# A change to a kernel

A Trainium2 kernel in Tile for eight cores. Each change is traced through the code before it is run; then its result is given, and at the end why.

## The inputs

From the reference program:

~~~python
D_MODEL = 1024
BATCH = 1
SEQ = 512
DEPTH = 2
N_EVEN = (DEPTH + 1) // 2
N_ODD = DEPTH // 2
EPS = 1e-6
GLA_HEADS = 4
GLA_DK = 64
GLA_DV = 128
GLA_RANK = 16
GLA_TAU = 16.0
GLA_CHUNK = 64
GLA_QK = GLA_HEADS * GLA_DK
GLA_V = GLA_HEADS * GLA_DV
SWA_HEADS = 8
SWA_KV_HEADS = 2
SWA_HEAD_DIM = 64
SWA_GROUP = SWA_HEADS // SWA_KV_HEADS
WINDOW = 128
SWA_BLOCK = 128
SWA_Q = SWA_HEADS * SWA_HEAD_DIM
SWA_KV = SWA_KV_HEADS * SWA_HEAD_DIM
N_BUCKETS = 32
MAX_DISTANCE = 128
IN_SPLITS = (GLA_QK, GLA_QK, GLA_V, GLA_V, GLA_RANK, SWA_Q, SWA_KV, SWA_KV)
IN_COLS = GLA_QK + GLA_QK + GLA_V + GLA_V + GLA_RANK + SWA_Q + SWA_KV + SWA_KV
MIX_OUT = GLA_V + SWA_Q
POOL_WINDOWS = (2, 4, 8, 16)
POOL_GROUP = D_MODEL // 4
D_FF = 4 * D_MODEL
kernel_name = "hybrid_gla_swa_pool_adaln"
_drawn_inputs = setup_float32
def setup_float32(seed: int = 0) -> dict:
    key = jax.random.key(0)
    ks = jax.random.split(key, 17)
    f32 = jnp.float32
    nrm = lambda k, s: jax.random.normal(k, s, f32)
    return {
        "x": nrm(ks[0], (BATCH, SEQ, D_MODEL)),
        "c": nrm(ks[1], (BATCH, D_MODEL)),
        "norm_w": 1.0 + 0.05 * nrm(ks[2], (DEPTH, 2, D_MODEL)),
        "ada_w": nrm(ks[3], (DEPTH, 2, D_MODEL, 3 * D_MODEL)) * (0.5 * D_MODEL ** -0.5),
        "ada_b": 0.01 * nrm(ks[4], (DEPTH, 2, 3 * D_MODEL)),
        "attn_w_in": nrm(ks[5], (N_EVEN, D_MODEL, IN_COLS)) * D_MODEL ** -0.5,
        "gla_w_gate": nrm(ks[6], (N_EVEN, GLA_RANK, GLA_QK)) * GLA_RANK ** -0.5,
        "gla_b_gate": 0.1 * nrm(ks[7], (N_EVEN, GLA_QK)),
        "gla_norm_w": 1.0 + 0.05 * nrm(ks[8], (N_EVEN, GLA_DV)),
        "attn_sinks": 0.5 * nrm(ks[9], (N_EVEN, SWA_HEADS)),
        "attn_w_out": nrm(ks[10], (N_EVEN, MIX_OUT, D_MODEL)) * MIX_OUT ** -0.5,
        "rel_bias": 0.5 * nrm(ks[11], (N_BUCKETS, SWA_HEADS)),
        "pool_w": nrm(ks[12], (N_ODD, 4, POOL_GROUP, POOL_GROUP)) * POOL_GROUP ** -0.5,
        "pool_scale": 1.0 + 0.1 * nrm(ks[13], (N_ODD, D_MODEL)),
        "mlp_w1": nrm(ks[14], (DEPTH, D_MODEL, D_FF)) * D_MODEL ** -0.5,
        "mlp_w2": nrm(ks[15], (DEPTH, D_FF, D_MODEL)) * D_FF ** -0.5,
        "final_norm_w": 1.0 + 0.05 * nrm(ks[16], (D_MODEL,)),
    }
def setup_float32(seed=0):
    import zlib
    import numpy as np
    out = dict(_drawn_inputs(seed))
    spreads = {}
    factors = {'gla_b_gate': 7.136,
     'gla_norm_w': 7.063,
     'attn_sinks': 8.0,
     'rel_bias': 2.931,
     'pool_scale': 3.237}
    for name, (base, spread) in spreads.items():
        noise = np.random.default_rng([zlib.crc32(name.encode()), seed]).standard_normal(out[name].shape)
        drawn = base * np.exp(spread * noise) if base else spread * noise
        out[name] = __import__('jax').numpy.asarray(drawn.astype(out[name].dtype))
    for name, factor in factors.items():
        out[name] = (out[name] * factor).astype(out[name].dtype)
    return out
def setup_inputs():
    return {k: jnp.asarray(v).astype(jnp.bfloat16) for k, v in setup_float32(0).items()}
~~~

## The kernel

This version passes the check below.

~~~python
import numpy as np
import ml_dtypes
import concourse.bass as bass
from concourse import mybir
A = mybir.AluOpType
AF = mybir.ActivationFunctionType
AX = mybir.AxisListType
BF = mybir.dt.bfloat16
F32 = mybir.dt.float32
U16 = mybir.dt.uint16
ALL = [list(range(8))]
EIGHT = ("core_a", "core_b", "hbm")
NH = 2
T = 256
NB = 2
NCH = 4
TS = 32
HALO = 16
W = TS + HALO
EPS = 1e-6
NEG = -1e30
def input_shard_spec():
    return {
        "ada_w": (None, None, None, EIGHT),
        "ada_b": (None, None, EIGHT),
        "attn_sinks": (None, EIGHT),
        "rel_bias": (None, EIGHT),
        "attn_w_out": (None, None, EIGHT),
        "mlp_w1": (None, None, EIGHT),
        "mlp_w2": (None, EIGHT, None),
    }
def _t5_bucket(dist):
    d = np.maximum(dist, 1).astype(np.float64)
    large = 16 + (np.log(d / 16) / np.log(128 / 16) * 16).astype(np.int32)
    large = np.minimum(large, 31)
    return np.where(dist < 16, dist, large).astype(np.int32)
def _tables():
    tab = np.zeros((128, 712), np.float32)
    idn, oh, msk = tab[:, 0:128], tab[0:33, 128:512], tab[:, 512:712]
    idn[:] = np.eye(128)
    msk[:, 192:200] = (np.arange(8)[None, :] == np.arange(128)[:, None] // 16)
    j = np.arange(128)[:, None] % 64
    msk[:, 0:64] = (np.arange(64)[None, :] >= j)
    msk[:, 64:192] = np.eye(128)[::-1]
    m = np.arange(384)
    dist = 255 - m
    ok = (dist >= 0) & (dist < 128)
    bk = _t5_bucket(np.maximum(dist, 0))
    oh[0:32] = (bk[None, :] == np.arange(32)[:, None]) & ok[None, :]
    oh[32] = np.where(ok, 0.0, NEG)
    cnt = np.ones((8 * NH, 8 * TS), np.float32)
    for hf in range(NH):
        for r in range(8):
            t = hf * T + r * TS + np.arange(TS)
            for c in range(8):
                w = 2 << (c // 2)
                cnt[hf * 8 + r, c * TS:(c + 1) * TS] = -1.0 / np.minimum(t + 1, w)
    b = ml_dtypes.bfloat16
    return tab.astype(b), cnt.astype(b)
def kernel(tc, ins, outs):
    nc = tc.nc
    out = outs[0]
    pid = nc.partition_id()
    V, S, G, PE, SP = nc.vector, nc.scalar, nc.gpsimd, nc.tensor, nc.sync
    tab_np, cnt_np = _tables()
    tab_d = nc.inline_tensor(tab_np, name="const_tab")
    cnt_d = nc.inline_tensor(cnt_np, name="cnt_tab")
    ET = mybir.EngineType
    with tc.manual_schedule(engines={ET.PE, ET.Activation, ET.DVE}), \
            tc.sbuf_pool(name="sb", bufs=1) as sb, tc.sbuf_pool(name="wk", bufs=2) as wk, \
            tc.psum_pool(name="pa", bufs=2) as pa, tc.psum_pool(name="ps", bufs=6) as ps:
        def bank(shape, dt=F32, name="bank"):
            return ps.tile(shape, dt, name=name, tag="bank")
        def accb(shape, name):
            return pa.tile(shape, F32, name=name, tag="acc")
        def tl(shape, dt, name, tag=None):
            return sb.tile(shape, dt, name=name, tag=tag or name)
        share = {"L1": "lg", "rs1": "og", "x4": "pr", "fin": "osq", "xq4": "xq", "x3b": "U"}
        def wt(shape, dt, name):
            return wk.tile(shape, dt, name=name, tag=share.get(name, name))
        def after(inst, dep):
            if dep is not None:
                tc.add_manual_dep(inst.ins, dep.ins.name, mybir.DependencyInfo(mybir.DependencyClass.Sync, mybir.DependencyReason.DATA), reason="pace")
            return inst
        def ld(dst, src, dep=None, q=None):
            return after((q or SP).dma_start(out=dst, in_=src), dep)
        def col(ap):
            return ap.rearrange("(p o) -> p o", o=1)
        S.preload_act_table_set("natural_log_exp_and_others")
        c_sb = tl([128, 8], BF, "c_sb")
        ld(c_sb[:], ins["c"][0, :].rearrange("(p k) -> p k", p=128))
        tab = tl([128, 712], BF, "tab")
        ident, oh, msk = tab[:, 0:128], tab[0:33, 128:512], tab[:, 512:712]
        h64 = (pid // 2) * 64
        wg = tl([128, 64], BF, "wg")
        ld(wg[:], ins["gla_w_gate"][0, :, bass.ds(h64, 64)].unsqueeze(0).to_broadcast([8, 16, 64]), q=S)
        vec = tl([44, 128], BF, "vec")
        ld(vec[32:44, :], ins["ada_b"].rearrange("l s (j p) -> (l s j) p", p=128), q=S)
        ld(vec[0:32, :], ins["norm_w"].rearrange("l s (k p) -> (l s k) p", p=128), q=S)
        xs = tl([128, 4, 1024], BF, "xs", "bigA")
        xv = ins["x"][0].rearrange("(n p) d -> p n d", p=128)
        ld(xs[:, 0:2], xv[:, 0:2])
        ada0 = tl([128, 8, 384], BF, "ada0", "ada0")
        ld(ada0[:], ins["ada_w"][0, 0].rearrange("(p k) n -> p k n", p=128))
        ld(tab[:], tab_d[:, :])
        wv = ins["attn_w_in"][0].rearrange("(k p) n -> p k n", p=128)
        h64 = (pid // 2) * 64
        wlr = tl([128, 8, 16], BF, "wlr")
        ld(wlr[:], wv[:, :, 1536:1552])
        Win = tl([128, 8, 9, 64], BF, "Win", "bigD")
        for n in (2, 3):
            ld(xs[:, n], xv[:, n])
        rel = tl([33, 1], BF, "rel")
        V.memset(rel[32:33, :], 1.0)
        ld(rel[0:32, :], ins["rel_bias"][:, :], q=S)
        mask = msk[:, 0:64].bitcast(U16)
        flip = msk[:, 64:192]
        bd = tl([128, 8, 64], BF, "bd")
        G.tensor_tensor(out=bd[:], in0=wg[:].unsqueeze(1).to_broadcast([128, 8, 64]), in1=msk[:, 192:200].unsqueeze(2).to_broadcast([128, 8, 64]), op=A.mult)
        bg = tl([128, 1], BF, "bg")
        V.memset(bg[:], 0.0)
        ld(bg[0:64, :], col(ins["gla_b_gate"][0, bass.ds(h64, 64)]), q=G)
        epst = tl([128, 1], F32, "epst")
        V.memset(epst[:], EPS)
        ones1 = tl([128, 128], BF, "ones1")
        V.memset(ones1[:], 1.0)
        ones_dv = tl([128, 128], BF, "ones_dv")
        V.memset(ones_dv[:], 1.0 / 128)
        ones_d = tl([128, 128], BF, "ones_d")
        V.memset(ones_d[:], 1.0 / 1024)
        reset = tl([64, 512], F32, "reset")
        V.memset(reset[:], 1.0)
        V.memset(reset[:].rearrange("p (n c) -> p n c", c=64)[:, :, 0:1], 0.0)
        zero = tl([128, 128], BF, "zero")
        V.memset(zero[:], 0.0)
        bandA = tl([128, 2, 256], BF, "bandA")
        V.memset(bandA[:, 0, 0:128], NEG)
        def warm(n, early=False):
            wb = bank([128, 512], name="warm")
            for _ in range(n):
                if early:
                    PE.matmul(wb[:], lhsT=ones1[:], rhs=ones1[:].unsqueeze(1).to_broadcast([128, 4, 128]), start=True, stop=True)
                else:
                    PE.matmul(wb[:], lhsT=ident, rhs=tab[:, 0:512], start=True, stop=True)
        def allgather(dst, src, pat, stream):
            with tc.collective(replica_groups=ALL, shared_outs=[dst], sems=1, stream=stream) as cc:
                n = cc.remote_dma_broadcast_einops(dst, src, remote_sem=cc.sems[0], repeat=pat)
                cc.wait_inc(cc.sems[0], n, acquire=[dst])
        ce = tl([128, 8], F32, "ce")
        S.activation(out=ce[:], in_=c_sb[:], func=AF.Exp, scale=-1.0)
        cd = tl([128, 8], F32, "cd")
        V.tensor_scalar(out=cd[:], in0=ce[:], scalar1=1.0, scalar2=None, op0=A.add)
        V.reciprocal(out=cd[:], in_=cd[:])
        sc = tl([128, 8], BF, "sc")
        V.tensor_tensor(out=sc[:], in0=cd[:], in1=c_sb[:], op=A.mult)
        vecT = None
        def load_vecT():
            nonlocal vecT
            vecT_p = bank([128, 44], BF, "vecT_p")
            PE.transpose(vecT_p[:], vec[:], ident[0:44, 0:44])
            vecT = tl([128, 60], F32, "vecT")
            V.tensor_copy(vecT[:, 0:44], vecT_p[:])
        mods = [None] * 4
        Avec = [None] * 4
        ada123 = tl([128, 3, 8, 384], BF, "ada123", "ada123")
        ada = [ada0[:]] + [ada123[:, i] for i in range(3)]
        def gemv(idx, name, now=True):
            n = len(idx)
            p = accb([128, 3 * n], "gemv_p") if False else bank([128, 3 * n], F32, "gemv_p")
            for a, i in enumerate(idx):
                for j in range(3):
                    for k in range(8):
                        PE.matmul(p[:, 3 * a + j:3 * a + j + 1], lhsT=ada[i][:, k, j * 128:(j + 1) * 128],
                                  rhs=sc[:, k:k + 1], start=(k == 0), stop=(k == 7))
            snd = tl([128, 3 * n], F32, "snd" + name)
            rcv = tl([128, 8, 3 * n], F32, "rcv" + name)
            def send():
                dep = V.tensor_tensor(out=snd[:], in0=p[:], in1=vecT[:, 32 + 3 * idx[0]:32 + 3 * idx[0] + 3 * n], op=A.add)
                allgather(rcv[:], snd[:], "R p f -> S p R f", "m")
                return dep
            def finish():
                for a, i in enumerate(idx):
                    m = tl([128, 24], F32, f"mod{i}")
                    V.tensor_copy(m[:].rearrange("p (r j) -> p r j", j=3), rcv[:, :, 3 * a:3 * a + 3])
                    mods[i] = m
                    av = tl([128, 8], F32, f"A{i}")
                    V.scalar_tensor_tensor(out=av[:], in0=m[:, 8:16], scalar=1.0, in1=vecT[:, 8 * i:8 * i + 8], op0=A.add, op1=A.mult)
                    Avec[i] = av
            return (send() if now else send), finish
        ssq = tl([128, 4], F32, "ssq")
        rst0 = tl([128, 4], F32, "rst0")
        bst = tl([128, 2, 2, 6], F32, "bst")
        lst0 = tl([128, 4], F32, "lst0")
        xn = tl([128, 4, 1024], BF, "xn", "bigB")
        xT = [None] * 2
        warm(8, True)
        ext = tl([1, 384], BF, "ext")
        band_ld = lambda: ld(bandA[:, 1, :], bass.AP(ext.tensor, ext[:].offset, [list(ext[:].ap[0]), [1, 128], [1, 256]]), q=G)
        def stats_dve(n2, q):
            b = (1, 2)[n2]
            V.bn_stats(out=bst[:, n2, q, :], in_=xs[:, b, q * 512:(q + 1) * 512])
            if q == 1:
                mv = tl([128, 2], F32, f"mv{n2}")
                V.bn_aggr(out=mv[:], in_=bst[:, n2])
                V.scalar_tensor_tensor(out=ssq[:, b:b + 1], in0=mv[:, 0:1], scalar=mv[:, 0:1], in1=mv[:, 1:2], op0=A.mult, op1=A.add)
        def stats_act(n2):
            a = (0, 3)[n2]
            junk = tl([128, 1024], BF, "junk", "sg")
            S.activation(out=junk[:], in_=xs[:, a, :], func=AF.Square, scale=1.0 / 32, accum_out=ssq[:, a:a + 1])
        def rstd(n2):
            sl = slice(2 * n2, 2 * n2 + 2)
            S.activation(out=lst0[:, sl], in_=ssq[:, sl], func=AF.Ln, bias=epst[:, 0:1])
            S.activation(out=rst0[:, sl], in_=lst0[:, sl], func=AF.Exp, scale=-0.5)
        def norm0(n2, ns=(0, 1)):
            for n in [2 * n2 + i for i in ns]:
                V.tensor_scalar(out=xn[:, n, :], in0=xs[:, n, :], scalar1=rst0[:, n:n + 1], scalar2=None, op0=A.mult)
        def norm(n2, n):
            if xT[n2] is None:
                b0, b1 = [bank([128, 4, 256], BF, "xT_p") for _ in range(2)]
                b2 = bank([128, 1, 256], BF, "xT_p") if n2 == 0 else b1[:, 3:4]
                xT[n2] = [b0[:, k] for k in range(4)] + [b1[:, k] for k in range(3)] + [b2[:, 0]]
            for k in range(8):
                PE.transpose(xT[n2][k][:, (n % 2) * 128:(n % 2) * 128 + 128], xn[:, n, k * 128:(k + 1) * 128], ident)
        def evac(n2, dve, act):
            ts = slice(n2 * T, n2 * T + T)
            for k in dve:
                V.tensor_scalar(out=hT[:, k, ts], in0=xT[n2][k], scalar1=Avec[0][:, k:k + 1], scalar2=mods[0][:, k:k + 1], op0=A.mult, op1=A.add)
            for k in act:
                S.activation(out=hT[:, k, ts], in_=xT[n2][k], func=AF.Identity, scale=Avec[0][:, k:k + 1], bias=mods[0][:, k:k + 1])
        stats_act(0)
        stats_dve(0, 0)
        stats_dve(0, 1)
        rstd(0)
        warm(4, True)
        gemv0, mod0_finish = gemv([0], "a", False)
        load_vecT()
        dep0 = gemv0()
        norm0(0)
        wl_p = bank([128, 128], BF, "wlrT_p")
        PE.transpose(wl_p[:], wlr[:].rearrange("p k r -> p (k r)"), ident)
        ep = bank([1, 384], F32, "ext_p")
        PE.matmul(ep[:], lhsT=rel[:], rhs=oh, start=True, stop=True)
        wlrT = tl([128, 128], BF, "wlrT")
        S.copy(wlrT[:], wl_p[:])
        S.copy(ext[:], ep[:])
        band_ld()
        norm(0, 0)
        wp = bank([128, 8, 64], F32, "wp")
        PE.matmul(wp[:], lhsT=wlrT[:], rhs=bd[:], start=True, stop=True)
        S.copy(Win[:, :, 7, :], wp[:])
        norm(0, 1)
        warm(3)
        oth = pid + 1 - (pid % 2) * 2
        for blk, off in ((8, pid * 64 + 1024), (2, h64 + 256), (3, (pid // 4) * 64 + 2064), (0, h64), (1, pid * 64 + 1552),
                         (4, oth * 64 + 512), (5, pid * 64 + 512), (6, (pid // 4) * 64 + 2192)):
            ld(Win[:, :, blk, :], wv[:, :, bass.ds(off, 64)], dep0)
        gnw = tl([128, 1], BF, "gnw")
        ld(gnw[64:128, :], col(ins["gla_norm_w"][0, bass.ds((pid % 2) * 64, 64)]), q=G)
        sink = tl([128, 1], BF, "sink")
        ld(sink[:], ins["attn_sinks"][0:1, 0:1].to_broadcast([128, 1]), q=G)
        vec2 = tl([16, 128], BF, "vec2")
        ld(vec2[0:8, :], ins["final_norm_w"].rearrange("(k p) -> k p", p=128), q=G)
        ld(vec2[8:16, :], ins["pool_scale"][0].rearrange("(k p) -> k p", p=128), q=G)
        wout = tl([128, 8, 128], BF, "wout")
        wov = ins["attn_w_out"][0]
        def ld_ada(i, dep):
            ld(ada[i], ins["ada_w"][i // 2, i % 2].rearrange("(p k) n -> p k n", p=128), dep)
        w1 = [tl([128, 8, 512], BF, f"w1_{l}") for l in range(2)]
        w2 = [tl([128, 4, 1024], BF, f"w2_{l}") for l in range(2)]
        def ld_w1(l, dep, ks=range(8)):
            k = slice(ks[0], ks[-1] + 1)
            ld(w1[l][:, k, :], ins["mlp_w1"][l].rearrange("(k p) n -> p k n", p=128)[:, k, :], dep)
        def ld_w2(l, dep, ms=range(4)):
            m = slice(ms[0], ms[-1] + 1)
            ld(w2[l][:, m, :], ins["mlp_w2"][l].rearrange("(m p) n -> p m n", p=128)[:, m, :], dep)
        ld_ada(1, dep0)
        ld(wout[64:128, :, :], wov[0:512, :].rearrange("(r p) n -> p r n", p=64), dep0)
        ld(wout[0:64, :, :], wov[512:1024, :].rearrange("(r p) n -> p r n", p=64), dep0)
        ld_w1(0, dep0)
        pw = tl([128, 4, 2, 256], BF, "pw")
        ic = tl([128, NH, 8, TS], BF, "ic")
        xo = tl([128, 4, 128], BF, "xo")
        G.tensor_copy(xo[:], xs[:, :, bass.ds(pid * 128, 128)])
        hT = tl([128, 8, 512], BF, "hT", "bigC")
        mod0_finish()
        stats_dve(1, 0)
        evac(0, (0, 1, 2, 3, 7), (4, 5, 6))
        stats_act(1)
        stats_dve(1, 1)
        bgf = tl([128, 1], F32, "bgf")
        G.tensor_copy(bgf[:], bg[:])
        G.tensor_copy(bandA[:, 0, 128:256], bandA[:, 1, 128:256])
        skT = tl([128, 128 + 512], BF, "skT")
        Vt = tl([128, 4, 192], BF, "Vt")
        Z = tl([64, 8, 128], F32, "Zst", "Z")
        stb = tl([64, 8, 128], BF, "stbt", "stb")
        aT = tl([128, 4, 128], BF, "aT")
        G.memset(aT[:], 0.0)
        XT1 = tl([128, 8, HALO + 512], BF, "XT1")
        G.memset(XT1[:, :, 0:HALO], 0.0)
        Uall = tl([128, NH, 8, T], BF, "Uall", "bigE")
        xres = tl([128, 512], BF, "xres")
        gnf = tl([128, 1], F32, "gnf")
        sinkf = tl([128, 1], F32, "sinkf")
        G.tensor_copy(sinkf[:], sink[:])
        G.tensor_copy(gnf[64:128, :], gnw[64:128, :])
        sps = [accb([128, 2, 256], "s_p") for _ in range(2)]
        ab = tl([128, 512], F32, "abt", "ab")
        mn = tl([128, 512], F32, "mn")
        ls = tl([128, 512], F32, "ls")
        sq = tl([128, 512], BF, "sq")
        bs, eb, enb = tl([64, 512], F32, "bs"), tl([64, 512], F32, "eb"), tl([64, 512], F32, "enb")
        qt, kt = tl([64, 512], BF, "qt"), tl([64, 512], BF, "kt")
        qtd = tl([64, 512], BF, "qtd")
        sg = tl([128, 512], F32, "sg", "sg")
        gsl = tl([128, 512], F32, "gsl")
        p3s, p2s, p1s = [None] * 2, [None] * 2, [None] * 2
        hs = [slice(h * T, h * T + T) for h in range(2)]
        order = ((0, 4, 1, 5, 2, 6, 3, 7), (0, 4, 1, 5, 2, 6, 3, 7))
        def proj(ps_, h, i, part=(0, 8)):
            if part[0] == 0:
                ps_[h] = bank([128, T], name="proj")
            for a in range(*part):
                k = order[h][a]
                PE.matmul(ps_[h][:], lhsT=Win[:, k, i:i + 2, :], rhs=hT[:, k, hs[h]], start=(a == 0), stop=(a == 7))
        def gate1(h):
            t, p = hs[h], p3s[h]
            S.activation(out=ab[:, t], in_=p[:], func=AF.Abs, bias=bgf[:, 0:1])
            S.activation(out=ab[:, t], in_=ab[:, t], func=AF.Exp, scale=-1.0)
            V.tensor_scalar(out=mn[:, t], in0=p[:], scalar1=bgf[:, 0:1], scalar2=0.0, op0=A.add, op1=A.min)
        def gate1b(h):
            S.activation(out=gsl[64:128, hs[h]], in_=p3s[h][64:128, :], func=AF.Copy, scale=gnf[64:128, 0:1])
        def gate2(h):
            t = hs[h]
            S.activation(out=ab[:, t], in_=ab[:, t], func=AF.Ln, bias=1.0)
            V.tensor_tensor(out=ls[:, t], in0=mn[:, t], in1=ab[:, t], op=A.subtract)
        def gate3(h):
            t = hs[h]
            S.activation(out=sg[64:128, t], in_=ls[64:128, t], func=AF.Exp)
            G.tensor_tensor(out=gsl[64:128, t], in0=gsl[64:128, t], in1=sg[64:128, t], op=A.mult)
        def keys(h):
            S.copy(skT[64:128, 128 + h * T:128 + h * T + T], p2s[h][64:128, :])
        def queries(h):
            S.activation(out=sq[64:128, hs[h]], in_=p1s[h][64:128, :], func=AF.Copy, scale=0.125)
        def scan(h):
            t = slice(h * T, h * T + T)
            V.tensor_tensor_scan(out=bs[:, t], data0=reset[:, t], data1=ls[0:64, t], initial=0.0, op0=A.mult, op1=A.add)
        def exps(h):
            t = slice(h * T, h * T + T)
            S.activation(out=enb[:, t], in_=bs[:, t], func=AF.Exp, scale=-1.0 / 16)
            S.activation(out=eb[:, t], in_=bs[:, t], func=AF.Exp, scale=1.0 / 16)
        def mk_k(h):
            t = slice(h * T, h * T + T)
            V.tensor_tensor(out=kt[:, t], in0=p2s[h][0:64, :], in1=enb[:, t], op=A.mult)
        def mk_q(h):
            t = slice(h * T, h * T + T)
            V.scalar_tensor_tensor(out=qt[:, t], in0=p1s[h][0:64, :], scalar=0.125, in1=eb[:, t], op0=A.mult, op1=A.mult)
            decayed(h)
        def decayed(h):
            n0 = 4 * h + (h == 0)
            n = 4 * h + 4 - n0
            v = lambda t_, o: t_[:, (n0 + o) * 64:(n0 + o + n) * 64].rearrange("p (n c) -> p n c", c=64)
            G.tensor_tensor(out=v(qtd, 0), in0=v(qt, 0), in1=v(eb, -1)[:, :, 63:64].to_broadcast([64, n, 64]), op=A.mult)
        def values(b, act=True):
            pv = bank([128, 192], name="pv")
            for k in range(8):
                PE.matmul(pv[:], lhsT=hT[:, k, b * 128:(b + 1) * 128], rhs=Win[:, k, 4:7, :], start=(k == 0), stop=(k == 7))
            if act:
                S.copy(Vt[:, b, :], pv[:])
            else:
                return lambda: V.tensor_copy(Vt[:, b, :], pv[:])
        pr, pT, mx, nm, sm, se, den, U, dsb, apb, opb = ([None] * 2 for _ in range(11))
        def scores(h):
            sp_ = sps[h]
            for j in range(2):
                b = 2 * h + j
                lq = sq[64:128, b * 128:(b + 1) * 128]
                if b == 0:
                    PE.matmul(sp_[:, j, 128:256], lhsT=lq, rhs=skT[64:128, 128:256], start=False, stop=False)
                else:
                    PE.matmul(sp_[:, j, :], lhsT=lq, rhs=skT[64:128, b * 128:b * 128 + 256], start=False, stop=(j == 1))
        def smax(h):
            mx[h], nm[h], sm[h], se[h] = (wt([128, 2], F32, n) for n in ("mx", "nm", "sm", "se"))
            V.tensor_reduce(out=mx[h][:], in_=sps[h][:], axis=AX.X, op=A.max)
        def smax2(h):
            V.tensor_scalar(out=nm[h][:], in0=mx[h][:], scalar1=sinkf[:, 0:1], scalar2=-1.0, op0=A.max, op1=A.mult)
        def soft(h, js=range(2)):
            if js[0] == 0:
                pr[h] = wt([128, 2, 256], BF, "pr")
            for j in js:
                S.activation(out=pr[h][:, j, :], in_=sps[h][:, j, :], func=AF.Exp, bias=nm[h][:, j:j + 1], accum_out=sm[h][:, j:j + 1])
            if js[-1] == 1:
                S.activation(out=se[h][:], in_=nm[h][:], func=AF.Exp, bias=sinkf[:, 0:1])
        def soft2(h):
            den[h] = wt([128, 2], F32, "den")
            V.tensor_tensor(out=den[h][:], in0=sm[h][:], in1=se[h][:], op=A.add)
            V.reciprocal(out=den[h][:], in_=den[h][:])
            for j in range(2):
                V.tensor_scalar(out=pr[h][:, j, :], in0=pr[h][:, j, :], scalar1=den[h][:, j:j + 1], scalar2=None, op0=A.mult)
        tps = [None] * 2
        def soft3(h, now=True):
            tp = tps[h] = bank([128, 4, 128], BF, "pT_p")
            for j in range(4):
                PE.transpose(tp[:, j, :], pr[h][:, j // 2, (j % 2) * 128:(j % 2) * 128 + 128], ident)
            if now:
                soft3b(h)
        def soft3b(h):
            pT[h] = wt([128, 4, 128], BF, "pT")
            (V.tensor_copy if h == 0 else S.copy)(pT[h][:], tps[h][:])
        def swa_out(h):
            U[h] = wt([128, T], BF, "U")
            swo = bank([64, T], name="swo")
            for j in range(2):
                b = 2 * h + j
                o_ = swo[:, j * 128:(j + 1) * 128]
                if b > 0:
                    PE.matmul(o_, lhsT=Vt[:, b - 1, 128:192], rhs=pT[h][:, 2 * j, :], start=True, stop=False)
                PE.matmul(o_, lhsT=Vt[:, b, 128:192], rhs=pT[h][:, 2 * j + 1, :], start=(b == 0), stop=True)
            S.copy(U[h][0:64, :], swo[:])
        def warm_abk(n):
            for _ in range(n):
                PE.matmul(abk[0][:].rearrange("p a c -> p (a c)"), lhsT=ident, rhs=tab[:, 0:384], start=True, stop=True)
        ken, abk, obs, ogs, lgs = ([None] * 2 for _ in range(5))
        def k_tr(h):
            kTp = bank([128, 2, 64], BF, "kTp")
            for j in range(2):
                b = 2 * h + j
                PE.transpose(kTp[:, j, :], kt[:, b * 128:(b + 1) * 128], ident[0:64, 0:64])
            ken[h] = wt([128, 2, 64], BF, "ken")
            V.tensor_copy(ken[h][:], kTp[:])
        def a_mm(h):
            abk[h] = bank([128, 6, 64], name="a_p")
            apb[h] = abk[h][:, 0:2, :]
            for n in range(4):
                pp = (n % 2) * 64
                cs = slice(h * T + n * 64, h * T + (n + 1) * 64)
                PE.matmul(apb[h][pp:pp + 64, n // 2, :], lhsT=kt[:, cs], rhs=qt[:, cs], start=True, stop=True)
        def ds_mm(h, js=range(2)):
            if js[0] == 0:
                dso = bank([64, 2, 128], name="ds_p")
                dsb[h] = (abk[h][0:64, 2:6, :].rearrange("p (a b) c -> p a (b c)", a=2), dso)
            for j in js:
                b = 2 * h + j
                for o in range(2):
                    PE.matmul(dsb[h][o][:, j, :], lhsT=ken[h][64 * o:64 * o + 64, j, :], rhs=Vt[64 * o:64 * o + 64, b, 0:128], start=True, stop=True)
        def state(g):
            if g == 7:
                return
            h, n = g // 4, g % 4
            d = dsb[h][n % 2][:, n // 2, :]
            if g == 0:
                V.tensor_copy(Z[:, 0, :], d)
            else:
                V.scalar_tensor_tensor(out=Z[:, g, :], in0=Z[:, g - 1, :], scalar=eb[:, g * 64 - 1:g * 64], in1=d, op0=A.mult, op1=A.add)
            G.tensor_copy(stb[:, g + 1, :], Z[:, g, :])
        def amask(h, i):
            pp = 64 * i
            V.copy_predicated(aT[pp:pp + 64, 2 * h:2 * h + 2, pp:pp + 64], mask[pp:pp + 64, :].unsqueeze(1).to_broadcast([64, 2, 64]), apb[h][pp:pp + 64])
        def o_mm(h, now=True):
            obs[h] = bank([128, T], name="o_p")
            op = obs[h][:]
            for j in range(2):
                b = 2 * h + j
                PE.matmul(op[:, j * 128:(j + 1) * 128], lhsT=Vt[:, b, 0:128], rhs=aT[:, b, :], start=True, stop=False)
                for i in range(2):
                    n = 2 * b + i
                    if n > 0:
                        PE.matmul(op[:, j * 128 + i * 64:j * 128 + (i + 1) * 64], lhsT=stb[:, n, :], rhs=qtd[:, n * 64:(n + 1) * 64], start=False, stop=(i == 1))
            def square():
                osq = wt([128, T], BF, "osq")
                S.activation(out=osq[:], in_=op, func=AF.Square)
                return osq
            return square() if now else square
        def o_gate(h):
            ogs[h] = wt([128, T], F32, "og")
            V.tensor_tensor(out=ogs[h][64:128, :], in0=obs[h][64:128, :], in1=gsl[64:128, h * T:h * T + T], op=A.mult)
        def o_rstd(h, osq):
            mb = bank([128, T], name="oms_p")
            PE.matmul(mb[:], lhsT=ones_dv[:], rhs=osq[:], start=True, stop=True)
            lg = lgs[h] = wt([128, T], F32, "lg")
            S.activation(out=lg[64:128, :], in_=mb[64:128, :], func=AF.Ln, bias=epst[64:128, 0:1])
            S.activation(out=lg[64:128, :], in_=lg[64:128, :], func=AF.Exp, scale=-0.5)
        def o_send(h):
            pace = V.tensor_tensor(out=U[h][64:128, :], in0=ogs[h][64:128, :], in1=lgs[h][64:128, :], op=A.mult)
            allgather(Uall[:, h], U[h][:], "R p f -> S p R f", h)
            return pace
        proj(p3s, 0, 7)
        gate1(0)
        proj(p2s, 0, 2)
        gate2(0)
        scan(0)
        proj(p1s, 0, 0)
        keys(0)
        rstd(1)
        queries(0)
        norm0(1, (0,))
        exps(0)
        PE.matmul(sps[0][:], lhsT=flip, rhs=bandA[:], start=True, stop=False)
        PE.matmul(sps[1][:], lhsT=flip, rhs=bandA[:, 1:2, :].to_broadcast([128, 2, 256]), start=True, stop=False)
        mk_k(0)
        mk_q(0)
        values(0)
        k_tr(0)
        scores(0)
        smax(0)
        smax2(0)
        a_mm(0)
        gate1b(0)
        values(1)
        norm0(1, (1,))
        ds_mm(0)
        norm(1, 2)
        gemv1, mod1_finish = gemv([1], "b", False)
        state(0)
        amask(0, 0)
        state(1)
        soft(0)
        amask(0, 1)
        state(2)
        gemv1()
        gate3(0)
        norm(1, 3)
        soft2(0)
        evac(1, (0,), (4,))
        q0 = o_mm(0)
        warm_abk(1)
        soft3(0)
        warm_abk(1)
        evac(1, (1,), (5,))
        o_rstd(0, q0)
        o_gate(0)
        evac(1, (2,), ())
        swa_out(0)
        pace = o_send(0)
        evac(1, (3,), (6, 7))
        ld_ada(2, pace)
        tpo = bank([128, 512], BF, "xo_p")
        for n in range(4):
            PE.transpose(tpo[:, n * 128:(n + 1) * 128], xo[:, n, :], ident)
        mod1_finish()
        state(3)
        warm_abk(2)
        proj(p3s, 1, 7)
        S.copy(xres[:], tpo[:])
        gown = tl([128, 1], F32, "gown")
        G.tensor_copy(gown[:], mods[0][:, bass.ds(pid + 16, 1)])
        def run(g):
            for _ in g:
                pass
        rall = tl([8, 512], BF, "rall")
        yo = [None] * 2
        def out_mm(h):
            y = yo[h] = bank([128, T], name="y_p")
            for r in range(8):
                PE.matmul(y[:], lhsT=wout[:, r, :], rhs=Uall[:, h, r, :], start=(r == 0), stop=(r == 7))
            return y
        def outproj(h):
            t0 = h * T
            y = yo[h] or out_mm(h)
            xb = wt([128, T], BF, "x1b")
            V.scalar_tensor_tensor(out=xb[:], in0=y[:], scalar=gown[:, 0:1], in1=xres[:, t0:t0 + T], op0=A.mult, op1=A.add)
            xq = wt([128, T], BF, "xq")
            pace = S.activation(out=xq[:], in_=xb[:], func=AF.Square)
            yield pace
            rp = bank([1, T], name="row_p")
            PE.matmul(rp[:], lhsT=ones_d[:, 0:1], rhs=xq[:], start=True, stop=True)
            rw = wt([1, T], BF, "rw")
            pace = S.copy(rw[:], rp[:])
            xdst = XT1[:, :, HALO + t0:HALO + t0 + T]
            rdst = rall[:, t0:t0 + T]
            with tc.collective(replica_groups=ALL, shared_outs=[xdst, rdst], sems=2, stream=h) as cc:
                n0 = cc.remote_dma_broadcast_einops(xdst, xb[:], remote_sem=cc.sems[0], repeat="R p f -> S p R f")
                n1 = cc.remote_dma_broadcast_einops(rdst, rw[:], remote_sem=cc.sems[1], repeat="R p f -> S (R p) f")
                cc.wait_inc(cc.sems[0], n0, acquire=[xdst])
                cc.wait_inc(cc.sems[1], n1, acquire=[rdst])
            yield pace
        sw = [tl([128, 4], F32, f"sw{l}") for l in range(2)]
        def scale_w1(l, ks=range(8), act=False, pool=False):
            i = 2 * l + 1
            for k in ks:
                w = w1[l][:, k, :]
                if pool:
                    G.tensor_tensor(out=w, in0=w, in1=Avec[i][:, k:k + 1].to_broadcast([128, 512]), op=A.mult)
                elif act or (l == 1 and k >= 6):
                    S.activation(out=w, in_=w, func=AF.Copy, scale=Avec[i][:, k:k + 1])
                else:
                    V.tensor_scalar(out=w, in0=w, scalar1=Avec[i][:, k:k + 1], scalar2=None, op0=A.mult)
        def shift_col(l):
            sh = tl([128, 8], BF, f"shb{l}")
            V.tensor_copy(sh[:], mods[2 * l + 1][:, 0:8])
            return sh
        def shift_mm(l, sh):
            cp = bank([128, 4], name="sw_p")
            for m in range(4):
                for k in range(8):
                    i = PE.matmul(cp[:, m:m + 1], lhsT=w1[l][:, k, m * 128:(m + 1) * 128], rhs=sh[:, k:k + 1], start=(k == 0), stop=(k == 7))
                    if k == m == 0:
                        first_mm[l] = i
            return lambda: V.tensor_copy(sw[l][:], cp[:])
        pwp = tl([128, 4, 2, 256], BF, "pwp", "Z")
        pgate = tl([128, 8], BF, "pgate")
        def pgate_col():
            V.tensor_tensor(out=pgate[:], in0=mods[2][:, 16:24], in1=vecT[:, 52:60], op=A.mult)
        def prep_pool0():
            tp_ = bank([8, 128], BF, "pgT_p")
            PE.transpose(tp_[:], pgate[:], ident)
            pgT = tl([8, 128], BF, "pgT")
            S.copy(pgT[:], tp_[:])
            return pgT
        pgb = [None] * 2
        def pool_gate(g2):
            pgb[g2] = bank([128, 2, 256], name="pg_p")
            for c in range(4):
                i = 4 * g2 + c
                PE.matmul(pgb[g2][:, c // 2, (c % 2) * 128:(c % 2) * 128 + 128], lhsT=ident[0:8, i:i + 1].to_broadcast([8, 128]), rhs=dg[:], start=True, stop=True)
        def pool_w(g):
            for k in range(2):
                V.scalar_tensor_tensor(out=pwp[:, g, k, :], in0=pw[:, g, k, :], scalar=Avec[2][:, 2 * g + k:2 * g + k + 1], in1=pgb[g // 2][:, g % 2, :], op0=A.mult, op1=A.mult)
        H = tl([128, NH, 4, T], BF, "H", "ada0")
        P0 = tl([128, NH, 2, 8, 4, W], BF, "P0", "bigD")
        S0 = tl([128, NH, 2, 8, 4, W], BF, "S0", "bigE")
        XT3 = tl([128, NH, 2, 8, 4, TS], BF, "XT3", "bigC")
        RSB = tl([128, NH, 8, TS], F32, "RSB")
        P1 = tl([128, NH, 4, 8, 2, TS], BF, "P1", "bigA")
        S1 = tl([128, NH, 4, 8, 2, TS], BF, "S1", "bigB")
        OG = tl([128, NH, 8, 256], BF, "OG", "ada123")
        X = [None] * 2
        first_mm = [None, None]
        class Mlp:
            def __init__(self, l, h):
                self.l, self.h, self.z_, self.ys = l, h, [None] * 4, [None] * 8
                self.rl = [None] * 4
                t0 = h * T
                if l == 0:
                    self.xr = lambda k: XT1[:, k, HALO + t0:HALO + t0 + T]
                else:
                    self.xr = lambda k: XT3[:, h, k // 4, :, k % 4, :]
                    self.rs = RSB[:, h]
                self.P = (P0 if l == 0 else P1)[:, h]
                self.D = (S0 if l == 0 else S1)[:, h]
            def z(self, *ms, ks=range(8)):
                l, h = self.l, self.h
                for m in ms:
                    if ks[0] == 0:
                        self.z_[m] = bank([128, T], name="z_p")
                    for k in ks:
                        first_mm[l] = PE.matmul(self.z_[m][:], lhsT=w1[l][:, k, m * 128:(m + 1) * 128], rhs=self.xr(k), start=(k == 0), stop=(k == 7))
            def stat(self):
                h = self.h
                msp = bank([128, T], name="ms1_p")
                L = wt([128, T], F32, "L1")
                rs = wt([128, T], F32, "rs1")
                PE.matmul(msp[:], lhsT=ones1[0:8, :], rhs=rall[:, h * T:h * T + T], start=True, stop=True)
                S.activation(out=L[:], in_=msp[:], func=AF.Ln, bias=epst[:, 0:1])
                S.activation(out=rs[:], in_=L[:], func=AF.Exp, scale=-0.5)
                self.rs = rs[:].rearrange("p (s t) -> p s t", t=TS)
            def sq(self, *ms):
                for m in ms:
                    S.activation(out=H[:, self.h, m, :], in_=self.rl[m][:], func=AF.Square)
            def ev(self, *ms, act=True):
                for m in ms:
                    z = self.z_[m]
                    st = lambda a: a.rearrange("p (s t) -> p s t", t=TS)
                    zn = wt([128, T], BF, "zn")
                    V.tensor_tensor(out=st(zn[:]), in0=st(z[:]), in1=self.rs, op=A.mult)
                    rl = self.rl[m] = wt([128, T], BF, "rl")
                    V.tensor_scalar(out=rl[:], in0=zn[:], scalar1=sw[self.l][:, m:m + 1], scalar2=0.0, op0=A.add, op1=A.max)
                    if act:
                        self.sq(m)
            def ymm(self, cs, ms):
                for c in cs:
                    if self.ys[c] is None:
                        self.ys[c] = bank([128, T], name="y_p")
                    for m in ms:
                        first_mm[self.l] = PE.matmul(self.ys[c][:], lhsT=w2[self.l][:, m, c * 128:(c + 1) * 128], rhs=H[:, self.h, m, :], start=(m == 0), stop=(m == 3))
            def y(self, *c2s):
                l, h, P = self.l, self.h, self.P
                o = HALO if l == 0 else 0
                gate = mods[2 * l + 1]
                for c2 in c2s:
                    if l == 0 and c2 == 0:
                        if h == 0:
                            G.memset(P[:, :, 0, :, 0:HALO], 0.0)
                        else:
                            G.tensor_copy(P[:, :, 0, :, 0:HALO], P0[:, 0, :, 7, :, TS:W])
                    if c2 == 0:
                        self.ymm(range(2), range(3))
                        self.ymm(range(2), (3,))
                    elif self.ys[2 * c2] is None:
                        self.ymm((2 * c2, 2 * c2 + 1), range(4))
                    for j in range(2):
                        c = 2 * c2 + j
                        yv = self.ys[c][:].rearrange("p (s t) -> p s t", t=TS)
                        Pc = P[:, c // 4, :, c % 4, o:o + TS] if l == 0 else P[:, c // 2, :, c % 2, :]
                        if j == 0:
                            V.tensor_scalar(out=Pc, in0=yv, scalar1=gate[:, 16 + c:17 + c], scalar2=None, op0=A.mult)
                        else:
                            S.activation(out=Pc, in_=yv, func=AF.Copy, scale=gate[:, 16 + c:17 + c])
                    if l == 0 and c2 % 2 == 1:
                        g = c2 // 2
                        (G if g == 0 else V).tensor_copy(P[:, g, 1:8, :, 0:HALO], P[:, g, 0:7, :, TS:W])
            def send(self):
                P, D, h = self.P, self.D, self.h
                n = 2 if self.l == 0 else 4
                dst = [D[:, g] for g in range(n)]
                with tc.collective(replica_groups=ALL, shared_outs=dst, sems=n, stream=h) as cc:
                    ns = [cc.remote_dma_broadcast_einops(dst[g], P[:, g], remote_sem=cc.sems[g], rearrange="R p S c t -> S p R c t") for g in range(n)]
                    for g in range(n):
                        cc.wait_inc(cc.sems[g], ns[g], acquire=[dst[g]])
        def mixer(h):
            t0 = h * T
            xw = wt([128, 8, W], BF, "xw")
            G.tensor_copy(xw[:], XT1[:, :, bass.ds(pid * TS + t0, W)])
            xq = wt([128, 8, W], BF, "xq2")
            x2 = tl([128, 8, TS], F32, f"x2_{h}")
            gs = [slice(4 * g, 4 * g + 4) for g in range(2)]
            xp = [accb([128, 4, W], "X") for _ in range(2)]
            for g in range(2):
                PE.matmul(xp[g][:], lhsT=ident, rhs=xw[:, gs[g]], start=True, stop=False)
                for r in range(8):
                    PE.matmul(xp[g][:], lhsT=ident, rhs=S0[:, h, g, r], start=False, stop=(r == 7))
                S.activation(out=xq[:, gs[g]], in_=xp[g][:], func=AF.Square)
                yield
            msp = bank([128, W], name="ms2_p")
            for c in range(8):
                PE.matmul(msp[:], lhsT=ones_d[:], rhs=xq[:, c, :], start=(c == 0), stop=(c == 7))
            L = wt([128, W], F32, "L2")
            S.activation(out=L[:], in_=msp[:], func=AF.Ln, bias=epst[:, 0:1])
            rs = wt([128, W], F32, "rs2")
            S.activation(out=rs[:], in_=L[:], func=AF.Exp, scale=-0.5)
            xh = wt([128, 8, W], BF, "xh")
            for g in (1, 0):
                V.tensor_tensor(out=xh[:, gs[g]], in0=xp[g][:], in1=rs[:].unsqueeze(1).to_broadcast([128, 4, W]), op=A.mult)
            for g in (1, 0):
                S.copy(x2[:, gs[g]], xp[g][:, :, HALO:W])
            yield
            yp = [bank([128, 4, TS], name="yp") for _ in range(2)]
            def pool_mm(g, src, last):
                for c in range(4 * g, 4 * g + 4):
                    for k in range(2):
                        PE.matmul(yp[g][:, c % 4, :], lhsT=pwp[:, c // 2, k, (c % 2) * 128:(c % 2) * 128 + 128], rhs=src(2 * (c // 2) + k),
                                  start=False, stop=(last and k == 1 and c % 4 == 3))
            for g in range(2):
                PE.matmul(yp[g][:], lhsT=zero[:], rhs=ident, start=True, stop=False)
                pool_mm(g, lambda k: xh[:, k, HALO:W], False)
            fin = wt([128, 8, TS], BF, "fin")
            t2, t4, t8 = wt([128, 6, W], BF, "t2"), wt([128, 4, W], BF, "t4"), wt([128, 2, W], BF, "t8")
            add = lambda o_, a, b: V.tensor_tensor(out=o_, in0=a, in1=b, op=A.add)
            add(t2[:, :, 1:W], xh[:, 2:8, 1:W], xh[:, 2:8, 0:W - 1])
            add(fin[:, 0:2], xh[:, 0:2, HALO:W], xh[:, 0:2, HALO - 1:W - 1])
            add(t4[:, :, 3:W], t2[:, 2:6, 3:W], t2[:, 2:6, 1:W - 2])
            add(fin[:, 2:4], t2[:, 0:2, HALO:W], t2[:, 0:2, HALO - 2:W - 2])
            add(t8[:, :, 7:W], t4[:, 2:4, 7:W], t4[:, 2:4, 3:W - 4])
            add(fin[:, 4:6], t4[:, 0:2, HALO:W], t4[:, 0:2, HALO - 4:W - 4])
            plb = wt([128, 8, TS], BF, "plb")
            V.tensor_tensor(out=plb[:, 0:4], in0=fin[:, 0:4], in1=ic[:, h, 0:4], op=A.mult)
            add(fin[:, 6:8], t8[:, :, HALO:W], t8[:, :, HALO - 8:W - 8])
            V.tensor_tensor(out=plb[:, 4:8], in0=fin[:, 4:8], in1=ic[:, h, 4:8], op=A.mult)
            yield
            x3 = tl([128, 8, TS], F32, f"x3_{h}")
            X[h] = x3
            x3b = wt([128, 8, TS], BF, "x3b")
            xq3 = wt([128, 8, TS], BF, "xq3")
            for g in range(2):
                pool_mm(g, lambda k: plb[:, k, :], True)
            for g in range(2):
                V.tensor_tensor(out=x3b[:, gs[g]], in0=x2[:, gs[g]], in1=yp[g][:], op=A.subtract)
                S.activation(out=xq3[:, gs[g]], in_=x3b[:, gs[g]], func=AF.Square)
            yield
            m3 = bank([128, TS], name="ms3_p")
            for c in range(8):
                PE.matmul(m3[:], lhsT=ones_d[:], rhs=xq3[:, c, :], start=(c == 0), stop=(c == 7))
            L3 = wt([128, TS], F32, "L3")
            S.activation(out=L3[:], in_=m3[:], func=AF.Ln, bias=epst[:, 0:1])
            r3 = wt([128, TS], F32, "r3")
            S.activation(out=r3[:], in_=L3[:], func=AF.Exp, scale=-0.5)
            dst = [XT3[:, h, 0], XT3[:, h, 1], RSB[:, h]]
            src = [x3b[:, gs[0]], x3b[:, gs[1]], r3[:]]
            pat = ["R p c t -> S p R c t"] * 2 + ["R p f -> S p R f"]
            with tc.collective(replica_groups=ALL, shared_outs=dst, sems=3, stream=h) as cc:
                ns = [cc.remote_dma_broadcast_einops(dst[i], src[i], remote_sem=cc.sems[i], repeat=pat[i]) for i in range(3)]
                for i in range(3):
                    cc.wait_inc(cc.sems[i], ns[i], acquire=[dst[i]])
            yield
            for g in range(2):
                V.tensor_tensor(out=x3[:, gs[g]], in0=x2[:, gs[g]], in1=yp[g][:], op=A.subtract)
            yield
        def final(h):
            fs = [accb([128, 4, TS], "F") for _ in range(2)]
            x4 = wt([128, 8, TS], F32, "x4")
            xq = wt([128, 8, TS], BF, "xq4")
            xf = wt([128, 8, TS], BF, "xf4")
            for g in range(2):
                gg = slice(4 * g, 4 * g + 4)
                for q in range(2):
                    for r in range(8):
                        PE.matmul(fs[g][:, 2 * q:2 * q + 2], lhsT=ident, rhs=S1[:, h, 2 * g + q, r], start=(r == 0), stop=(r == 7))
                V.tensor_tensor(out=x4[:, gg], in0=fs[g][:], in1=X[h][:, gg], op=A.add)
                S.activation(out=xq[:, gg], in_=x4[:, gg], func=AF.Square)
                V.tensor_tensor(out=xf[:, gg], in0=x4[:, gg], in1=vecT[:, 44 + 4 * g:48 + 4 * g].unsqueeze(2).to_broadcast([128, 4, TS]), op=A.mult)
                yield
            tp = bank([128, 2, 128], BF, "ot_p")
            for j in range(4):
                for i in range(2):
                    PE.transpose(tp[32 * j:32 * j + 32, i, :], xf[:, 2 * j + i, :], ident)
            m4 = bank([128, 1], name="ms4_p")
            for j in range(4):
                for c in range(8):
                    PE.matmul(m4[32 * j:32 * j + 32, :], lhsT=xq[:, c, :], rhs=ones_d[:, 0:1], start=(c == 0), stop=(c == 7))
            L4 = wt([128, 1], F32, "L4")
            S.activation(out=L4[:], in_=m4[:], func=AF.Ln, bias=epst[:, 0:1])
            S.activation(out=L4[:], in_=L4[:], func=AF.Exp, scale=-0.5)
            ot = wt([128, 256], BF, "ot")
            V.tensor_scalar(out=ot[:], in0=tp[:].rearrange("p a b -> p (a b)"), scalar1=L4[:, 0:1], scalar2=None, op0=A.mult)
            np_ = 1 + h
            ps_ = [slice(128 // np_ * q, 128 // np_ * (q + 1)) for q in range(np_)]
            dst = [OG[p_, h] for p_ in ps_]
            with tc.collective(replica_groups=ALL, shared_outs=dst, sems=np_, stream=h) as cc:
                ns = [cc.remote_dma_broadcast_einops(dst[q], ot[ps_[q], :], remote_sem=cc.sems[q], repeat="R p f -> S p R f") for q in range(np_)]
                for q in range(np_):
                    cc.wait_inc(cc.sems[q], ns[q], acquire=[dst[q]])
            yield
            for j in range(4):
                (SP if j % 2 == 0 or h == 0 else S).dma_start(
                    out=out[0, h * T:(h + 1) * T, j * 256:(j + 1) * 256].rearrange("(r p) d -> p r d", p=TS), in_=OG[32 * j:32 * j + 32, h])
            yield
        m0A, m0B, m1A, m1B = Mlp(0, 0), Mlp(0, 1), Mlp(1, 0), Mlp(1, 1)
        xA, xB, fA, fB = mixer(0), mixer(1), final(0), final(1)
        sh0 = shift_col(0)
        o0, o1 = outproj(0), outproj(1)
        gate1(1)
        proj(p2s, 1, 2)
        gate2(1)
        scan(1)
        out_mm(0)
        keys(1)
        exps(1)
        next(o0)
        sw0_copy = shift_mm(0, sh0)
        sw0_copy()
        scale_w1(0, (5, 6), pool=True)
        scale_w1(0, range(0, 2))
        pace = [i for i in o0][-1]
        ld_w2(0, pace)
        for hf in range(NH):
            ld(ic[:, hf].rearrange("p c t -> p (c t)"), cnt_d[bass.ds(pid + hf * 8, 1), :].to_broadcast([128, 8 * TS]), pace)
        ld_ada(3, pace)
        scale_w1(0, (7,), True)
        proj(p1s, 1, 0)
        queries(1)
        mk_k(1)
        mk_q(1)
        values(2)
        k_tr(1)
        scores(1)
        smax(1)
        smax2(1)
        values(3)
        a_mm(1)
        ds_mm(1)
        gate1b(1)
        soft(1)
        scale_w1(0, range(2, 5))
        m0A.z(0)
        m0A.stat()
        m0A.z(1, ks=range(0, 4))
        state(4)
        amask(1, 0)
        state(5)
        amask(1, 1)
        state(6)
        gate3(1)
        soft2(1)
        soft3(1)
        q1 = o_mm(1)
        m0A.z(1, ks=range(4, 8))
        m0A.ev(0, act=False)
        o_gate(1)
        o_rstd(1, q1)
        swa_out(1)
        m0A.ev(1, act=False)
        pace = o_send(1)
        ld(pw[:], ins["pool_w"][0].rearrange("g (k p) n -> p g k n", p=128), pace)
        m0A.sq(0, 1)
        m0A.z(2)
        m0A.ev(2)
        m0A.z(3)
        m0A.ev(3)
        gemv23, mod23_finish = gemv([2, 3], "c", False)
        gemv23()
        vecT2_p = bank([128, 16], BF, "vecT2_p")
        PE.transpose(vecT2_p[:], vec2[:], ident[0:16, 0:16])
        V.tensor_copy(vecT[:, 44:60], vecT2_p[:])
        m0A.y(0)
        next(o1)
        m0A.y(1)
        pace = [i for i in o1][-1]
        ld_w1(1, pace, range(0, 4))
        mod23_finish()
        sh1 = shift_col(1)
        pgate_col()
        m0A.y(2)
        dg = prep_pool0()
        m0A.y(3)
        m0A.send()
        pool_gate(0)
        pool_w(0)
        pool_gate(1)
        m0B.stat()
        m0B.z(0)
        m0B.ev(0)
        m0B.z(1)
        ld_w1(1, first_mm[0], range(4, 8))
        m0B.ev(1)
        pool_w(1)
        m0B.z(2)
        ld_w2(1, first_mm[0])
        m0B.ev(2)
        m0B.z(3)
        m0B.ev(3)
        pool_w(2)
        pool_w(3)
        next(xA)
        next(xA)
        m0B.y(0)
        next(xA)
        sw1_copy = shift_mm(1, sh1)
        sw1_copy()
        scale_w1(1, range(3))
        m0B.y(1)
        m0B.ymm((4, 5), range(4))
        next(xA)
        m0B.y(2)
        next(xA)
        scale_w1(1, range(3, 6))
        m0B.y(3)
        m0B.send()
        next(xA)
        next(xA)
        scale_w1(1, range(6, 8))
        next(xB)
        m1A.z(0)
        m1A.ev(0)
        m1A.z(1)
        next(xB)
        m1A.ev(1)
        m1A.z(2)
        next(xB)
        m1A.ev(2)
        m1A.z(3)
        m1A.ev(3)
        next(xB)
        m1A.y(0)
        next(xB)
        m1A.y(1)
        next(xB)
        m1A.y(2, 3)
        next(xB)
        m1A.send()
        for m in range(4):
            m1B.z(m)
            m1B.ev(m)
        next(fA)
        m1B.y(0)
        next(fA)
        m1B.y(1)
        run(fA)
        m1B.y(2, 3)
        m1B.send()
        next(fB)
        warm(4)
        run(fB)
~~~

## The check

Each version is built for the chip and then run in the instruction-level simulator with its race detector on. The run must end, and the outputs must be finite and agree with the reference within bounds. A version can fail by a data race, a semaphore race, a deadlock, NaN or inf, wrong values, a read of memory that it has not written, or a refusal by the build. The simulator fills memory that was never written with NaN and refuses most reads of bytes that still belong to an earlier tile. Tile gives a tile its slot at its first write; tiles of one tag take their slots in the order in which the code first writes them, while other ready work may be reordered; a deadlock over slots is found when the kernel is built. The race detector takes semaphore waits and drains, with what follows from them, as order. Queue order serves between TensorE's matmuls and transposes, except in the row-tile case below; on another engine it does not order a compute instruction's write after an earlier compute instruction's read, whatever the distance. It also counts as data races, when nothing orders them, two engines on one PSUM bank and 32-partition quadrant, reads included; two matmuls from different row tiles of one tiling mode into one bank and quadrant; and two Pool instructions in which different Q7 cores both read or both write the same 16 partitions, the cores being counted from each operand's start partition. A wait on an engine's compute instruction covers its earlier compute instructions. Most reads of SBUF or PSUM bytes last written under another tensor's name are refused, padding included.

## Change 1, to the kernel above

~~~diff
--- before.py
+++ after.py
@@ -419,7 +419,7 @@
             S.copy(U[h][0:64, :], swo[:])
         def warm_abk(n):
             for _ in range(n):
-                PE.matmul(abk[0][:].rearrange("p a c -> p (a c)"), lhsT=ident, rhs=tab[:, 0:384], start=True, stop=True)
+                PE.matmul(sps[0][:].rearrange("p a c -> p (a c)"), lhsT=ident, rhs=tab[:, 0:512], start=True, stop=True)
         ken, abk, obs, ogs, lgs = ([None] * 2 for _ in range(5))
         def k_tr(h):
             kTp = bank([128, 2, 64], BF, "kTp")
@@ -525,7 +525,6 @@
         q0 = o_mm(0)
         warm_abk(1)
         soft3(0)
-        warm_abk(1)
         evac(1, (1,), (5,))
         o_rstd(0, q0)
         o_gate(0)
@@ -838,29 +837,31 @@
         next(o0)
         sw0_copy = shift_mm(0, sh0)
         sw0_copy()
-        scale_w1(0, (5, 6), pool=True)
-        scale_w1(0, range(0, 2))
+        scale_w1(0, (5, 6, 7), pool=True)
+        mk_k(1)
+        scale_w1(0, range(0, 1))
+        proj(p1s, 1, 0)
+        queries(1)
+        k_tr(1)
+        mk_q(1)
+        scores(1)
+        smax(1)
+        smax2(1)
+        values(2)
         pace = [i for i in o0][-1]
         ld_w2(0, pace)
         for hf in range(NH):
             ld(ic[:, hf].rearrange("p c t -> p (c t)"), cnt_d[bass.ds(pid + hf * 8, 1), :].to_broadcast([128, 8 * TS]), pace)
         ld_ada(3, pace)
-        scale_w1(0, (7,), True)
-        proj(p1s, 1, 0)
-        queries(1)
-        mk_k(1)
-        mk_q(1)
-        values(2)
-        k_tr(1)
-        scores(1)
-        smax(1)
-        smax2(1)
-        values(3)
+        soft(1)
+        gate3(1)
+        scale_w1(0, range(1, 3))
+        vt3 = values(3, False)
+        vt3()
         a_mm(1)
         ds_mm(1)
+        scale_w1(0, range(3, 5))
         gate1b(1)
-        soft(1)
-        scale_w1(0, range(2, 5))
         m0A.z(0)
         m0A.stat()
         m0A.z(1, ks=range(0, 4))
@@ -869,7 +870,6 @@
         state(5)
         amask(1, 1)
         state(6)
-        gate3(1)
         soft2(1)
         soft3(1)
         q1 = o_mm(1)
~~~

### Trace

1. The hunks, in order.
 - `warm_abk`: its target goes from `abk[0]` (384 columns) to `sps[0]` (512 columns, tag `acc`), with rhs `tab[:, 0:512]`.
 - One `warm_abk(1)` after `soft3(0)` is removed.
 - `scale_w1(0, ...)` is re-split. `mk_k(1)`, `proj(p1s, 1, 0)`, `queries(1)`, `k_tr(1)`, `mk_q(1)`, `scores(1)`, `smax(1)`, `smax2(1)` and `values(2)` move ahead of the rest of `o0`.
 - `soft(1)` and `gate3(1)` move ahead of `values(3)`, which now evacuates on VectorE through `vt3()`.
 - `gate1b(1)` stays after `ds_mm(1)`, and the old `gate3(1)` after `state(6)` is removed.

2. Warm target. `sps[0]` is `[128, 2, 256]` F32, 2048 bytes per partition, which is exactly one bank. The rearranged output is `[128, 512]`, and `tab` has 712 columns, so `0:512` is in range and `ld(tab[:], tab_d[:, :])` filled it. Is anything in `sps[0]` still needed? `smax(0)` and `soft(0)` are its readers, and both precede `o_mm(0)` in the code. Tile tracks that write after read, so the first warm matmul waits for the `Exp` reads.

3. Could `start=True` on `sps[0]` spoil the accumulation waiting in `sps[1]`? `sps[1]` was seeded by the `flip` matmul and gets its `start=False` scores in `scores(1)`. The Trainium skill's PSUM page says that a `first_mm` clears only the bits of the bank that holds its output. The two `acc` tiles sit in two banks, so the bits of `sps[1]` survive. The next `acc` tiles are the `xp` tiles of `mixer(0)`, written long after the last warm matmul and after `soft(1)`.

4. Scaling coverage. Before: 5, 6 on Pool, 0, 1 on VectorE, 7 on ScalarE, 2 to 4 on VectorE. After: 5, 6, 7 on Pool, then 0, then 1, 2, then 3, 4. Each k of 0 to 7 is scaled once, all before `m0A.z(0)` in the code. `shift_mm(0, sh0)` reads the unscaled `w1[0]` earlier. The new Pool operation for k=7 takes SBUF operands starting at partition 0, with distinct bytes per k, which is the form already used for 5 and 6.

5. Banks of tag `bank`, six slots, in program order. After `out_mm(0)`: p3s[1], p2s[1], yo[0], three. `next(o0)` frees yo[0]. `sw_p` makes three and is copied out. `mk_k(1)` is the last reader of p2s[1], leaving p3s[1]. `proj(p1s, 1, 0)` makes two, and `k_tr(1)` makes three until `ken` is copied. `mk_q(1)` frees p1s[1]. `values(2)`, the row tile and `values(3)` each add one short-lived tile. `a_mm(1)` and `ds_mm(1)` bring p3s[1], abk[1] and the second state tile, three; `gate1b(1)` then frees p3s[1]. z0, `ms1_p` and z1 stay within six. No slot cycle appears.

6. Attention operands of half 1. `mk_k(1)` reads p2s[1] and `enb`, written by `proj(p2s, 1, 2)` and `exps(1)` above it. `queries(1)` and `mk_q(1)` follow `proj(p1s, 1, 0)`. `k_tr(1)` reads `kt` after `mk_k(1)`. `scores(1)` reads `sq` and `skT`, written by `queries(1)`, `keys(0)` and `keys(1)`. `soft(1)` follows `smax2(1)`, so `nm[1]` exists. Each first read here has its writer earlier.

7. `values(3, False)` returns `lambda: V.tensor_copy(Vt[:, b, :], pv[:])` with b=3, and `vt3()` is called at once, before `ds_mm(1)` reads `Vt[..., 3, 0:128]`. One PSUM source and an SBUF destination on VectorE are legal.

8. `gate3(1)`. Its lines are `S.activation(out=sg[64:128, t], in_=ls[64:128, t], func=AF.Exp)` and `G.tensor_tensor(out=gsl[64:128, t], in0=gsl[64:128, t], in1=sg[64:128, t], op=A.mult)`, with t = columns 256 to 511. `ls` for half 1 was written by `gate2(1)`. Who writes `gsl[64:128, 256:512]` before this read? `gsl` is written only by `gate1b(h)` and by `gate3(h)` itself. `gate1b(0)` and `gate3(0)` covered columns 0 to 255.

9. Half 0 has `gate1b(0)` after `a_mm(0)` and `gate3(0)` after `gemv1()`, so the write comes first. For half 1 the old code had `gate1b(1)`, then `gate3(1)` after `state(6)`. The new order is `soft(1)`, `gate3(1)`, ..., `ds_mm(1)`, `scale_w1(0, range(3, 5))`, `gate1b(1)`. So `in0` is read before its only producer has been traced.

10. Could Tile's ordering rescue it? Dependencies come from the order in which the accesses are traced. The Pool multiply is traced first, so `gate1b(1)` becomes a later write that waits for it, and nothing makes the multiply wait for `gate1b(1)`. `gsl` has its own tag and no memset, so columns 256 to 511 of partitions 64 to 127 were never written under that name. The multiply reads 256 unwritten fp32 values per partition on every schedule.

11. What follows if the read were tolerated: `gate1b(1)` overwrites the product with `p3s[1]` scaled by `gnf`, without the sigmoid factor. `o_gate(1)` would then use an ungated-by-sigmoid value for tokens 256 to 511. Those are wrong values, but they come after the unwritten read.

12. Weighing. Warm target, bank count, scaling coverage and the moved attention steps all close. The certain fault is the read of `gsl[64:128, 256:512]` by `gate3(1)` ahead of `gate1b(1)`, independent of timing. NaN from that product and wrong second-half outputs are its consequences and rank behind it. The forecast is a failure by a read of never-written memory.

Verdict before the run: it reads memory that it has not written, or goes out of bounds (chance of passing: 3 in 100).

### Result

The version read memory that it had not written, or went out of bounds.

~~~text
concourse.bass_interp.WorkerFailure: Worker process crashed during simulation: 1 (exit code 1), 2 (exit code 1), 3 (exit code 1), 4 (exit code 1), 7 (exit code 1), 8 (exit code 1)
Worker 1 raised RuntimeError: Attempt to read data for sbuf tensor gsl_345 (id: 78) accessed memory that's uninitialized
(The other workers' errors are in this exception's `raised`, and on stderr.)
~~~

## Trying a fix

Steps 8 to 10 found this. The message's `gsl_345` (id 78), reported by worker 1, is the tile `gsl` that `gate3(1)` reads before `gate1b(1)` fills columns 256 to 511. The producer must come first; moving it up keeps `gate3(1)` at its new early place.

~~~diff
--- before.py
+++ after.py
@@ -855,4 +855,5 @@
         ld_ada(3, pace)
         soft(1)
+        gate1b(1)
         gate3(1)
         scale_w1(0, range(1, 3))
@@ -862,5 +863,4 @@
         ds_mm(1)
         scale_w1(0, range(3, 5))
-        gate1b(1)
         m0A.z(0)
         m0A.stat()
~~~

`gate1b(1)` needs only `p3s[1]` and `gnf`, both written earlier, and now fills `gsl` before the Pool multiply, which Tile makes wait. It also ends the last use of `p3s[1]` before `values(3)`, so the six slots are less full. The remaining risk is a fault hidden so far: the multiply starts at partition 64 and now stands closer to the Pool scalings that start at 0. That pairing weighs lightly, since similar neighbours passed before. Chance of passing: 88 in 100.

The patched version passed the check.

The run confirms that `gate1b(1)` ahead of `gate3(1)` closes the unwritten read, and the forecast's Pool doubt brought no report; the patched version was not run on a chip. The patch cures the fault and keeps the early `gate3(1)`. It gives up only the late place of the ScalarE copy, which now stands before `values(3)`. Moving `gate3(1)` down to just after the old `gate1b(1)` would also restore the order.

## Why change 1 failed

The rule that decides the case is in the check's text: most reads, this Pool multiply's among them, need an earlier write of the same bytes. Tile takes its dependencies from the order of the code, so it can make a read wait only for a write traced before it. The kernel before the change was protected because `gate1b(1)` stood ahead of `gate3(1)`. A chip would be harmed: by the code's order the product is overwritten and the second half loses its `sg` factor.

The trace in hindsight. The forecast before the change's run was right. Steps 8 to 10 decided it, and they hold.

In step 5, "the row tile" is `row_p`, which the remainder of `o0` allocates after `values(2)`.

Step 11, the lost sigmoid factor, follows from the same order and is absent from the patched version. The patched version keeps the new warm target, the re-split scaling and the moved attention steps, so its pass settles the doubts of steps 2 to 7 as far as the check goes.

To carry over. When a step that reads a tile is moved earlier, or a write that it needs is moved later, find the writes that give it its values on those columns and partitions and confirm that they still come earlier in the code; Tile orders a read only behind writes traced before it.
